# A change to a kernel

A Trainium2 kernel in raw Bass. Each change is traced through the code before it is run; then its result is given, and at the end why.

## The inputs

From the reference program:

~~~python
D_MODEL = 1024
BATCH = 1
SEQ = 512
DEPTH = 2
N_MIXERS = 2
Q_BLOCK = 128
NORM_EPS = 1e-6
FOX_HEADS = 16
FOX_HEAD_DIM = D_MODEL // FOX_HEADS
FOX_WIDTH = FOX_HEADS * FOX_HEAD_DIM
MLA_HEADS = 16
MLA_NOPE_DIM = 64
MLA_ROPE_DIM = 32
MLA_V_DIM = 64
MLA_Q_RANK = 384
MLA_KV_RANK = 256
ROPE_BASE = 10000.0
D_FF = 2816
CONV_WIDTH = 3
N_FOX_LAYERS = (DEPTH + 1) // 2
N_MLA_LAYERS = DEPTH // 2
kernel_name = 'hybrid_fox_mla_convffn_adaln'
_drawn_inputs = setup_inputs
def setup_inputs(seed: int = 0) -> dict:
    key = jax.random.key(seed)
    ks = jax.random.split(key, 20)
    D = D_MODEL
    nrm = jax.random.normal
    f32 = jnp.float32
    x = nrm(ks[0], (BATCH, SEQ, D), f32)
    c = nrm(ks[1], (BATCH, D), f32)
    ada_w = nrm(ks[2], (DEPTH, 2, D, 3 * D), f32) * D ** -0.5
    ada_b = 0.02 * nrm(ks[3], (DEPTH, 2, 3 * D), f32)
    fox_w_in = nrm(ks[4], (N_FOX_LAYERS, D, 3 * FOX_WIDTH + FOX_HEADS), f32) * D ** -0.5
    fox_w_in = fox_w_in.at[..., 3 * FOX_WIDTH:].multiply(0.1)
    fox_b_f = jnp.linspace(2.0, 6.0, FOX_HEADS, dtype=f32)[None, :] + 0.1 * nrm(ks[5], (N_FOX_LAYERS, FOX_HEADS), f32)
    fox_w_o = nrm(ks[6], (N_FOX_LAYERS, FOX_WIDTH, D), f32) * FOX_WIDTH ** -0.5
    mla_w_a = nrm(ks[7], (N_MLA_LAYERS, D, MLA_Q_RANK + MLA_KV_RANK + MLA_ROPE_DIM), f32) * D ** -0.5
    mla_g_q = 1.0 + 0.02 * nrm(ks[8], (N_MLA_LAYERS, MLA_Q_RANK), f32)
    mla_g_kv = 1.0 + 0.02 * nrm(ks[9], (N_MLA_LAYERS, MLA_KV_RANK), f32)
    mla_w_uq = nrm(ks[10], (N_MLA_LAYERS, MLA_Q_RANK, MLA_HEADS * (MLA_NOPE_DIM + MLA_ROPE_DIM)), f32) * MLA_Q_RANK ** -0.5
    mla_w_ukv = nrm(ks[11], (N_MLA_LAYERS, MLA_KV_RANK, MLA_HEADS * (MLA_NOPE_DIM + MLA_V_DIM)), f32) * MLA_KV_RANK ** -0.5
    mla_w_o = nrm(ks[12], (N_MLA_LAYERS, MLA_HEADS * MLA_V_DIM, D), f32) * (MLA_HEADS * MLA_V_DIM) ** -0.5
    ffn_w_in = nrm(ks[13], (DEPTH, D, 2 * D_FF), f32) * D ** -0.5
    ffn_conv_w = nrm(ks[14], (DEPTH, CONV_WIDTH, 2 * D_FF), f32) * CONV_WIDTH ** -0.5
    ffn_conv_b = 0.02 * nrm(ks[15], (DEPTH, 2 * D_FF), f32)
    ffn_w_out = nrm(ks[16], (DEPTH, D_FF, D), f32) * D_FF ** -0.5
    final_g = 1.0 + 0.02 * nrm(ks[17], (D,), f32)
    return {'x': x, 'c': c, 'ada_w': ada_w, 'ada_b': ada_b,
            'fox_w_in': fox_w_in, 'fox_b_f': fox_b_f, 'fox_w_o': fox_w_o,
            'mla_w_a': mla_w_a, 'mla_g_q': mla_g_q, 'mla_g_kv': mla_g_kv,
            'mla_w_uq': mla_w_uq, 'mla_w_ukv': mla_w_ukv, 'mla_w_o': mla_w_o,
            'ffn_w_in': ffn_w_in, 'ffn_conv_w': ffn_conv_w, 'ffn_conv_b': ffn_conv_b,
            'ffn_w_out': ffn_w_out, 'final_g': final_g}
def setup_inputs(seed=0):
    import zlib
    import numpy as np
    out = dict(_drawn_inputs(seed))
    spreads = {}
    factors = {'mla_g_q': 8.0, 'mla_g_kv': 8.0, 'ffn_conv_b': 3.645, 'final_g': 2.886}
    for name, (base, spread) in spreads.items():
        noise = np.random.default_rng([zlib.crc32(name.encode()), seed]).standard_normal(out[name].shape)
        drawn = base * np.exp(spread * noise) if base else spread * noise
        out[name] = jnp.asarray(drawn.astype(out[name].dtype))
    for name, factor in factors.items():
        out[name] = (out[name] * factor).astype(out[name].dtype)
    return out
~~~

## The kernel

This version passes the check below. Parts that the changes do not touch are left out, as marked.

~~~python
from contextlib import ExitStack
import numpy as np
import concourse.bass as bass
from concourse import mybir
F32 = mybir.dt.float32
F32R = mybir.dt.float32r
BF16 = mybir.dt.bfloat16
ALU = mybir.AluOpType
ACT = mybir.ActivationFunctionType
AX = mybir.AxisListType
P = 128
D = 1024
DT = D // P
S = 512
QB = S // P
HEADS = 16
HD = 64
PAIRS = HEADS // 2
ROPE = 32
MQ = HD + ROPE
QR, KVR = 384, 256
QRT, KVRT = QR // P, KVR // P
FF = 2816
FFT = FF // P
DOWN_K = (8, 7, 7)
SUBS = 4
MODT = 3 * DT
# ... lines 28 to 35 left out
C_MA = C_DOWN0 + 3 * DT
C_KR = C_MA + QRT + KVRT
C_MLA = C_KR + 1
C_MLAO = C_MLA + 2 * HEADS
C_UP1 = C_MLAO + DT
C_DOWN1 = C_UP1 + 2 * FFT
C_END = C_DOWN1 + 3 * DT
C_UP, C_DOWN = (C_UP0, C_UP1), (C_DOWN0, C_DOWN1)
# ... lines 44 to 46 left out
T_DOWN0 = T_UP0 + 2 * FFT
T_MA = T_DOWN0 + DT
T_KR = T_MA + QRT + KVRT
T_MLA = T_KR + 1
T_MLAO = T_MLA + 2 * HEADS
T_UP1 = T_MLAO + DT
T_DOWN1 = T_UP1 + 2 * FFT
T_UP, T_DOWN = (T_UP0, T_UP1), (T_DOWN0, T_DOWN1)
U_FOX, U_MLA = 0, HEADS * QB
FOX_TR = 2 * QB + 1
MLA_TR = QB + 1
R_FOX = 0
R_MLA = R_FOX + FOX_TR * PAIRS
# ... lines 60 to 66 left out
GW = D // QB
GT = GW // P
GK = AW // D
BLOCKS = 4
BW = D // BLOCKS
BT = BW // P
# ... lines 73 to 86 left out
MLA_FILL = (0, 3, 7, 11, 15, 18, 21, 33, 33)
OUT_SUM = {5: 1}
# ... lines 89 to 94 stand in the diff
V_GQ = V_GF + DT
V_GKV = V_GQ + QRT
V_ROWS = V_GKV + KVRT
# ... lines 98 to 110 left out
def build(nc, x, c, ada_w, ada_b, fox_w_in, fox_b_f, fox_w_o, mla_w_a, mla_g_q, mla_g_kv,
          mla_w_uq, mla_w_ukv, mla_w_o, ffn_w_in, ffn_conv_w, ffn_conv_b, ffn_w_out, final_g,
          rope, out):
    with ExitStack() as ctx:
        def sb(name, shape, dt):
            return ctx.enter_context(nc.sbuf_tensor(name, shape, dt))
        def sem(name):
            return ctx.enter_context(nc.semaphore(name))
# ... lines 119 to 124 left out
        hh = sb("hh", [P, DT, S], F32R)
        hl = sb("hl", [P, DT, S], F32R)
        gh = sb("gh", [P, FFT * S], F32R)
        gl = sb("gl", [P, FFT * S], F32R)
        raw = sb("raw", [P, 2, DT, P], F32)
        wh = sb("wh", [P, 2, DT, P], F32R)
        wl = sb("wl", [P, 2, DT, P], F32R)
        tmp = sb("tmp", [P, 6, S], F32)
        ssq = sb("ssq", [P, S], F32)
# ... lines 134 to 141 left out
        ones = sb("ones", [P, P], F32)
        inv_n = sb("inv_n", [P, 3], F32)
        cols = sb("cols", [P, V_ROWS], F32)
        conv = sb("conv", [P, 2, 4, 2 * FFT], F32)
        mod = sb("mod", [P, SUBS, MODT], F32)
        csil = sb("csil", [P, DT], F32)
        eps = sb("eps", [P, 1], F32)
# ... lines 149 to 154 stand in the diff
        rsum = sb("rsum", [P, 8], F32)
        rinv = sb("rinv", [P, 8], F32)
        def bank(name):
            return ctx.enter_context(nc.psum_tensor(name, [P, S], F32))
        PJ = [bank(f"pj{i}") for i in range(2)]
        SC = [bank(f"sc{i}") for i in range(2)]
        TR = [bank(f"tr{i}") for i in range(2)]
# ... lines 162 to 167 stand in the diff
            return g[:, (13 + 2 * par) * S:(14 + 2 * par) * S]
        def k_tile(g, par):
# ... lines 170 to 187 left out
        def tr_at(u):
            return u if u == 0 else u + 1
# ... lines 190 to 199 left out
        def ccol(l, tap, f):
            return conv[:, l, tap, f:f + 1] if isinstance(f, int) else conv[:, l, tap, bass.ds(f, 1)]
# ... lines 202 to 204 left out
        F_PSUM = OV[0]
        hpre = [tmp[:, 2 + i, :] for i in range(2)]
# ... lines 207 to 217 left out
        def mla_v(x):
            return (x + 4) // MLA_TR
        raw_in = [sem(f"raw_in{i}") for i in range(2)]
        w_hi = sem("w_hi")
        w_lo = sem("w_lo")
# ... lines 223 to 228 stand in the diff
        rope_in = sem("rope_in")
        consts = sem("consts")
# ... lines 231 to 256 left out
        mod_ok = sem("mod_ok")
        sil = sem("sil")
        sq = sem("sq")
        ssq_s = sem("ssq_s")
# ... lines 261 to 265 left out
        h_hi = sem("h_hi")
        h_lo = sem("h_lo")
        cn_pre = sem("cn_pre")
        cn_hi = sem("cn_hi")
        cn_lo = sem("cn_lo")
# ... lines 271 to 287 left out
        silu_s = sem("silu_s")
# ... lines 289 to 313 left out
        def landed(n0, i, per):
            return slot_count(n0) if not per else i * (slot_count(n0 + per) - slot_count(n0)) + slot_count(n0)
# ... lines 316 to 391 left out
                def up(i, j):
                    slot_free(i * 2 + (C_UP[l] + j))
                    c0 = i * P + j * FF
                    load(C_UP[l] + j, DT, ffn_w_in[l][:, c0:c0 + P] if isinstance(i, int) else
                         ffn_w_in[l][:, bass.ds(c0, P)])
# ... lines 397 to 479 left out
        def _(act):
            def split(n0, i=0, per=0):
                kt = chunk_k(n0)
                n = i * per + n0
                act.wait_ge(raw_in[n0 % 2], landed(n0, i, per))
                if per or n0 >= 2:
                    act.wait_ge(mm, n - 1)
                act.activation(wh[:, n0 % 2, 0:kt, :], raw[:, n0 % 2, 0:kt, :], ACT.Copy).then_inc(w_hi, 1)
            def sqrt_table(n):
                act.activation(early[:, n:n + 1], eps[:, 0:1], ACT.Sqrt)
            def norm(n):
# ... lines 491 to 493 left out
                act.activation(stat[:, 0, :], OV[0][:, 0:QB], ACT.Sqrt, bias=eps[:, 0:1]).then_inc(dev, 1)
            def modulated(k):
                act.wait_ge(mod_ok, k)
                for kt in range(DT):
# ... lines 498 to 504 stand in the diff
                    act.wait_ge(block_cols, b - 1)
                act.activation(block_row_sb(b), block_psum(b), ACT.Copy).then_inc(block_sb, 1)
            act.wait_ge(cols_t, 1)
            act.activation(cols[:, :], TR[0][:, 0:V_ROWS], ACT.Copy).then_inc(cols_r, 1)
            act.wait_ge(cols_r, 1)
            act.activation(csil[:, :], cols[:, V_C:V_C + DT], ACT.Silu).then_inc(sil, 1)
# ... lines 511 to 592 left out
            def turned(h, b, r, bk):
                act.wait_ge(tr_r, r + 1)
                act.activation(pt32(h, b), TR[bk][:, 0:(b + 1) * P].rearrange("p (k q) -> p k q", q=P), ACT.Copy
                               ).then_inc(p_out, 1)
# ... lines 597 to 620 left out
            def split_after(n0, i, per, nxt):
                act.wait_ge(mm, i * per + (n0 + 1))
                if nxt is None:
                    split(n0 + 2, i, per)
                else:
                    split(nxt + n0 + 2)
# ... lines 627 to 633 left out
                fox_step(last, w, w < 4, 6 * last)
            def latents_hi(n, done):
# ... lines 636 to 648 stand in the diff
                        residual(i * 2 + j, i * 2 + (T + j), norm_n, j)
                    split_after(C + j, i, 2, nxt)
                    if nxt is None or j == 0:
                        residual(i * 2 + j, i * 2 + (T + j), norm_n, j)
# ... lines 653 to 663 left out
            def mlp(l, norm_n):
                C, T = C_UP[l], T_UP[l]
                def pair(i, par, nxt):
                    m = i * 2 + par
                    for side, y in ((0, tmp[:, par, :]), (1, tmp[:, 2 + par, :])):
                        j = 2 * par + side
                        split_after(C + j, i, 4, nxt)
                        f = m + side * FFT
                        act.activation(y, PJ[(T + j) % 2][:, :], ACT.Identity, bias=ccol(l, 3, f),
                                       scale=ccol(l, 2, f)).then_inc(ev_a, 1)
                    act.wait_ge(ev_d, i * 4 + (T + 2 * par + 1))
                    act.activation(tmp[:, par, :], tmp[:, par, :], ACT.Silu).then_inc(silu_s, 1)
                if l == 0:
                    act.activation(early[:, 7:8], eps[:, 0:1], ACT.Silu)
                    for i in range(UP_FLAT):
                        for par in range(2):
                            pair(i, par, None)
# ... lines 681 to 687 stand in the diff
                for par in range(2):
                    pair(FFT // 2 - 1, par, 4 * (FFT // 2 - 1))
# ... lines 690 to 695 stand in the diff
                        if final:
                            sqrt_table(norm_n)
                            residual(i * 2 + 1, i * 2 + (T + 1), norm_n, 1)
                        if nxt is not None and C + nxt + j + 2 >= C_END:
                            act.wait_ge(mm, C + nxt + j + 1)
# ... lines 701 to 713 left out
            dense(C_FOXO, T_FOXO, 1)
            norm(1)
# ... lines 716 to 728 stand in the diff
                    latents_hi(KVRT, 0)
            norm(N_CQ)
            act.activation(early[:, 7:8], eps[:, 0:1], ACT.Exp)
            latents_hi(QRT, KVRT)
            split(C_KR + 2)
            act.wait_ge(kr, 2)
            act.activation(k32(0)[MQ:P, :], k32(0)[HD:MQ, :], ACT.Copy).then_inc(ev_a, 1)
            def mla_nope(n_q, par):
                act.wait_ge(mm, n_q + 1)
                act.activation(q32(par)[0:HD, :], PJ[T_MLA % 2][0:HD, :], ACT.Copy, scale=MLA_SCALE
                               ).then_inc(ev_a, 1)
            def mla_take_v(n_kv):
                act.wait_ge(mm, n_kv + 1)
                act.activation(vT[0:HD, :], PJ[(T_MLA + 1) % 2][HD:P, :], ACT.Copy).then_inc(ev_a, 1)
            split_after(C_MLA, 0, 0, 0)
            mla_nope(C_MLA, 0)
            split_after(C_MLA + 1, 0, 0, 0)
            mla_take_v(C_MLA + 1)
            def mla_step(t, s, fill, nxt):
                j, b = s // QB, s % QB
# ... lines 749 to 761 stand in the diff
                    pair_take(t + (s // QB // 2 - 1), PAIRS)
                if fill and b == 1:
                    mla_nope(t * 4 + n0, 1 - j)
                if fill and b == 3:
                    act.wait_ge(tr_r, R + (MLA_TR * j + 2))
# ... lines 767 to 772 left out
            with act.Fori(1, last) as t:
                for s in range(8):
                    mla_step(t, s, True, None)
            for s in range(12):
# ... lines 777 to 783 stand in the diff
                for t in range(QB):
                    act.wait_ge(fin_t, QB * f + t + 1)
                    act.activation(xs[t][:, f * S:(f + 1) * S], SC[t % 2][:, :], ACT.Copy).then_inc(fin_e, 1)
        @block.vector
        def _(dve):
            def f32(ap):
                return ap.bitcast(F32)
            def split(n0, i=0, per=0):
                kt = chunk_k(n0)
                dve.wait_ge(w_hi, i * per + (n0 + 1))
                dve.tensor_tensor(wl[:, n0 % 2, 0:kt, :], raw[:, n0 % 2, 0:kt, :],
                                  f32(wh[:, n0 % 2, 0:kt, :]), ALU.subtract).then_inc(w_lo, 1)
            def split_after(n0, i, per, nxt):
                if nxt is None:
                    split(n0 + 2, i, per)
                elif nxt + n0 + 2 < C_END:
                    split(nxt + n0 + 2)
# ... lines 801 to 823 left out
            def ada_step(p):
# ... lines 825 to 828 left out
                for t in range(GK if is_gate else 1):
                    w, was = [ada_tiles(q)[:, t, :] if is_gate else ada_w_sb[:, q % 2, :] for q in (p, p - 1)]
                    c_col = csil[:, g * GK + t:g * GK + t + 1] if is_gate else csil[:, g:g + 1]
                    if g:
                        ins = dve.scalar_tensor_tensor(out=w, in0=w, scalar=c_col, in1=was, op0=ALU.mult, op1=ALU.add)
                    else:
                        ins = dve.tensor_scalar(w, w, c_col, None, ALU.mult)
# ... lines 836 to 841 left out
            def block_shift_scale(b):
                both = mod[:, 0, 0:2 * DT].rearrange("p (s t) -> p s t", s=2)[:, :, b * BT:(b + 1) * BT]
                dve.wait_ge(block_cols, b + 1)
                dve.tensor_tensor(both, block_turned(b).rearrange("p (s t) -> p s t", s=2),
                                  cols[:, V_B:V_B + 2 * DT].rearrange("p (s t) -> p s t", s=2)[:, :, b * BT:(b + 1) * BT],
                                  ALU.add).then_inc(block_pre, 1)
# ... lines 848 to 862 stand in the diff
                            block_shift_scale(1)
# ... lines 864 to 867 left out
                    if kt >= 2:
                        dve.wait_ge(h_lo, DT * k + kt - 1)
                    dve.scalar_tensor_tensor(out=hpre[kt % 2], in0=xT[:, kt, :],
                                             scalar=mod[:, k, DT + kt:DT + kt + 1], in1=OV[1][:, :],
# ... lines 872 to 878 stand in the diff
                dve.wait_ge(ssq_s, kt + 1)
                dve.tensor_tensor(ssq[:, :], ssq[:, :], sqb[kt % 2], ALU.add).then_inc(ssq_s, 1)
            norm(0)
            dve.wait_ge(consts, 6)
            dve.tensor_tensor(pick[:, :], ident[:, 0:P:HD], ident[:, HD // 2:P:HD], ALU.add).then_inc(pick_ok, 1)
            block_shift_scale(0)
            dve.wait_ge(f_hi, 1)
            dve.tensor_tensor(f_wl[:, :, :], f_raw[:, :, :], f32(f_wh[:, :, :]), ALU.subtract).then_inc(f_lo, 1)
# ... lines 887 to 971 left out
            def xtile(m):
                return xT[:, m, :] if isinstance(m, int) else xT[:, bass.ds(m, 1), :]
            def residual(m, j, tile_n, bk, k, norm_n):
                add(m, bk, k)
                square_add(m, j, tile_n, norm_n)
            def add(m, bk, k):
                g = mod[:, k, 2 * DT + m:2 * DT + m + 1] if isinstance(m, int) else \
# ... lines 979 to 984 stand in the diff
                dve.wait_ge(ev_a, tile_n + 1)
                dve.wait_ge(ssq_s, m + (SSQ_END[norm_n - 1] + 1))
                dve.tensor_tensor(ssq[:, :], ssq[:, :], sqb[j % 2], ALU.add).then_inc(ssq_s, 1)
# ... lines 988 to 993 stand in the diff
                    add(i * 2 + j, (T + j) % 2, k)
# ... lines 995 to 1001 stand in the diff
                        if n in ADA_OUT:
                            ada_step(ADA_OUT[n])
                else:
                    for j in range(2):
                        step(0, j, None, j == 0)
                    with dve.Fori(1, DT // 2 - 1) as i:
                        for j in range(2):
                            step(i, j, None)
                for j in range(2):
# ... lines 1011 to 1024 stand in the diff
                        dve.wait_ge(tap, i * 4 + (2 * FFT * l + j + 1))
                        dve.scalar_tensor_tensor(out=y[:, 2:S], in0=bk[:, 0:S - 2], scalar=ccol(l, 0, f),
                                                 in1=y[:, 2:S], op0=ALU.mult, op1=ALU.add).then_inc(ev_d, 1)
                        if side == 0 and l == 0 and isinstance(i, int) and ADA_END[1] <= UP_ADA + m < ADA_END[4]:
                            ada_step(UP_ADA + m)
                    dve.wait_ge(silu_s, m + (FFT * l + 1))
                    dve.wait_ge(ev_d, i * 4 + (T + 2 * par + 2))
                    dve.tensor_tensor(tile(gh, m), yg, yv, ALU.mult).then_inc(g_hi, 1)
                    dve.wait_ge(g_hi, m + (FFT * l + 1))
                    dve.tensor_tensor(yv, yg, yv, ALU.mult).then_inc(gate_s, 1)
# ... lines 1035 to 1041 stand in the diff
                    for i in range(UP_FLAT):
                        for par in range(2):
                            pair(i, par, None)
                            if 4 * i + 2 * par - 4 in UP_SUM:
                                rows_add(UP_SUM[4 * i + 2 * par - 4])
                for par in range(2):
# ... lines 1048 to 1056 stand in the diff
                            dve.wait_ge(mm, i * 6 + (C + j + 1))
# ... lines 1058 to 1063 stand in the diff
                                ada_step(DOWN_ADA[c0])
                            if c0 == 1:
# ... lines 1066 to 1068 left out
                dve.memset(ssq[:, :], 0.0).then_inc(ssq_s, 1)
# ... lines 1070 to 1079 left out
            shift_scale(1)
            norm(1)
# ... lines 1082 to 1114 stand in the diff
                    dve.wait_ge(ev_d, T_MA + KVRT)
                    latents_pre(KVRT, N_CKV, V_GKV)
                    latents_lo(KVRT, 0)
            norm(N_CQ)
# ... lines 1119 to 1125 stand in the diff
            dve.tensor_tensor(kt[0:ROPE, :], bk[HD:MQ, :], rope_sb[HD:MQ, :], ALU.mult).then_inc(kr, 1)
            dve.tensor_tensor(rope_sb[0:ROPE, :], bk[MQ:P, :], rope_sb[MQ:P, :], ALU.mult).then_inc(ev_d, 1)
            split(C_KR + 2)
            dve.wait_ge(kr, 1)
            dve.wait_ge(ev_d, T_KR + 1)
            dve.tensor_tensor(k32(0)[HD:MQ, :], kt[0:ROPE, :], rope_sb[0:ROPE, :], ALU.add).then_inc(kr, 1)
            def mla_rotate(n_q, par):
                dve.wait_ge(mm, n_q + 1)
                dve.scalar_tensor_tensor(out=q32(par)[HD:P, :], in0=PJ[T_MLA % 2][HD:P, :], scalar=MLA_SCALE,
                                         in1=rope_sb[HD:P, :], op0=ALU.mult, op1=ALU.mult).then_inc(ev_d, 1)
            def mla_take_k(n_kv, par):
                dve.wait_ge(mm, n_kv + 1)
                dve.tensor_copy(k32(par)[0:HD, :], PJ[(T_MLA + 1) % 2][0:HD, :]).then_inc(ev_d, 1)
            split_after(C_MLA, 0, 0, 0)
            mla_rotate(C_MLA, 0)
            split_after(C_MLA + 1, 0, 0, 0)
            mla_take_k(C_MLA + 1, 0)
            def mla_step(t, s, fill, nxt):
# ... lines 1144 to 1153 stand in the diff
                    normalise(s - 1, t * 8 + (U_MLA + s - 1), (s - 1) % QB)
                if s < 8 and b == 3:
                    dve.wait_ge(tr_r, R + (MLA_TR * j + 2))
                    dve.tensor_copy(v32_half(j), tr_half((R_MLA + MLA_TR * j + 1) % 2)).then_inc(v_out, 1)
                if b == 3 and s != 7 and not (first(t) and s == 3):
                    pair_take(t + (s // QB // 2 - 1), PAIRS)
                if fill and b == 1:
# ... lines 1161 to 1166 stand in the diff
                mla_step(0, s, True, None)
            last = HEADS // 2 - 1
            with dve.Fori(1, last) as t:
                for s in range(8):
                    mla_step(t, s, True, None)
            for s in range(12):
                mla_step(last, s, s < QB, 4 * last)
# ... lines 1174 to 1180 stand in the diff
            for kt in range(DT):
                dve.scalar_tensor_tensor(out=xT[:, kt, :], in0=xT[:, kt, :],
                                         scalar=cols[:, V_GF + kt:V_GF + kt + 1], in1=OV[1][:, :],
                                         op0=ALU.mult, op1=ALU.mult).then_inc(fin, 1)
        @block.tensor
        def _(pe):
            def product(n0, i, per, j0, j1, rh, rl, bank_, start=True, stop=True, low=None):
                s = n0 % 2
                kts = chunk_k(n0)
                if j0 == 0:
                    pe.wait_ge(w_hi, i * per + (n0 + 1))
                    pe.wait_ge(w_lo, i * per + (n0 + 1))
                for j in range(j0, min(j1, 3 * kts)):
                    kt, term = divmod(j, 3)
                    if low is not None and kt == 0:
                        term = (0, 2, 1)[term]
                        if term == 1:
                            pe.wait_ge(h_lo, low)
                    ins = pe.matmul(bank_[:, :], (wl if term == 2 else wh)[:, s, kt, :],
                                    (rl if term == 1 else rh)(kt),
                                    start=start and j == 0, stop=stop and j == 3 * kts - 1)
                    if j == 3 * kts - 1:
                        ins.then_inc(mm, 1)
            def bank_free(tile_n):
                if not isinstance(tile_n, int) or tile_n >= 2:
                    pe.wait_ge(ev_a, tile_n - 1)
                    pe.wait_ge(ev_d, tile_n - 1)
# ... lines 1208 to 1211 left out
            def two_tiles(C, T, h0, lag=4):
                for kt in range(DT + lag):
                    if kt < DT:
                        if kt == 0:
                            bank_free(T)
                            pe.wait_ge(h_hi, h0 + 1)
                        else:
                            pe.wait_ge(h_lo, h0 + kt + 1)
                        product(C, 0, 0, 3 * kt, 3 * kt + 3, h_h, h_l, PJ[T % 2], low=h0 + 1)
                    if kt >= lag:
                        if kt == lag:
                            bank_free(T + 1)
                        product(C + 1, 0, 0, 3 * (kt - lag), 3 * (kt - lag) + 3, h_h, h_l, PJ[(T + 1) % 2])
            def norm(n, col):
                pe.wait_ge(ssq_s, SSQ_END[n])
                for b in range(QB):
                    ins = pe.matmul(OV[0][:, b:b + 1], ssq[:, b * P:(b + 1) * P], inv_n[:, col:col + 1],
                                    start=True, stop=True)
                ins.then_inc(mean, 1)
            def mean_most(n):
                pe.wait_ge(ssq_s, SSQ_END[n])
                for b in range(QB):
                    pe.matmul(OV[0][:, b:b + 1], ssq[:, b * P:(b + 1) * P], inv_n[:, 0:1],
                              start=b == 0, stop=False)
            def mean_last(n, tile_n):
                pe.wait_ge(ev_a, tile_n + 1)
                for b in range(QB):
                    ins = pe.matmul(OV[0][:, b:b + 1], sqb[1][:, b * P:(b + 1) * P], inv_n[:, 0:1],
                                    start=False, stop=b == QB - 1)
                ins.then_inc(mean, 1)
            def norm_over(n, tile_n):
                mean_most(n)
                idle_products(2)
                mean_last(n, tile_n)
# ... lines 1246 to 1251 stand in the diff
            def spread(n):
                pe.wait_ge(rstd, n + 1)
                for b in range(QB):
                    ins = pe.matmul(OV[1][:, b * P:(b + 1) * P], stat[:, 1, b:b + 1].broadcast_to([P, P]),
                                    ident[:, :], start=True, stop=True)
                ins.then_inc(rb, 1)
            def ada_sum(n):
# ... lines 1259 to 1267 left out
                to = OV[1] if n < 2 else SC[1] if is_gate else SC[0]
                for t in range(GK if is_gate else 1):
                    for i in range(QB):
                        if is_gate:
                            ins = pe.matmul(to[32 * i:32 * i + 1, 0:GW], ones[:, 0:1],
                                            ada_tiles(p)[:, t, i * GW:(i + 1) * GW], start=t == 0, stop=t == GK - 1)
                        else:
                            ins = pe.matmul(to[32 * i:32 * i + 1, :], ones[:, 0:1],
# ... lines 1276 to 1514 left out
            def mlp(l):
                def up(i, js):
# ... lines 1517 to 1525 stand in the diff
                    for u in range(2, 2 * FFT):
                        up(u // 4, (u % 4,))
# ... lines 1528 to 1551 left out
                            rows_turn(DOWN_SUM[n - 2])
            turn_gate(0)
# ... lines 1554 to 1574 stand in the diff
                return hl[:, kt, :]
            def ukv_h(kt):
                return ckv_tile(gh, kt)
# ... lines 1578 to 1580 left out
            for kt in range(QRT):
                pe.wait_ge(cn_lo, KVRT + kt + 1)
# ... lines 1583 to 1586 left out
            def mla_step(t, s, fill):
                j, b = s // QB, s % QB
                R = t * (2 * MLA_TR) + R_MLA
                n0 = C_MLA + 2 * (j + 1)
                t0 = t * 4 + (T_MLA + 2 * (j + 1))
                if fill:
                    for w, (a, e, rh, rl) in enumerate(((0, 9, uq_h, uq_l), (9, 15, ukv_h, ukv_l))):
                        lo, hi = max(6 * b, a), min(6 * b + 6, e)
# ... lines 1595 to 1612 left out
                if s < 8 and b == 2:
                    for q in range(QB):
                        ins = pe.transpose(TR[(R_MLA + MLA_TR * j + 1) % 2][:, q * HD:(q + 1) * HD],
# ... lines 1616 to 1623 left out
            for s in range(12):
                mla_step(last, s, s < QB)
# ... lines 1626 to 1632 stand in the diff
            spread(6)
            for f in range(2):
                pe.wait_ge(fin, 4 * (f + 1))
                for t in range(QB):
                    if 4 * f + t >= 2:
                        pe.wait_ge(fin_e, 4 * f + t - 1)
                    for q in range(4):
                        ins = pe.transpose(SC[t % 2][:, q * P:(q + 1) * P], xT[:, 4 * f + q, t * P:(t + 1) * P],
# ... lines 1641 to 1663 left out
~~~

## The check

Each version is built for the chip and then run in the instruction-level simulator with its race detector on. The run must end, and the outputs must be finite and agree with the reference within bounds. A version can fail by a data race, a semaphore race, a deadlock, NaN or inf, wrong values, a read of memory that it has not written, or a refusal by the build. The simulator fills memory that was never written with NaN and refuses most reads of bytes that still belong to an earlier tile.

## Change 1, to the kernel above

~~~diff
--- before.py
+++ after.py
@@ -89,6 +89,9 @@
 FOX_ADA = {(n // 8, n % 8): p for p, n in enumerate((3, 7, 10, 12, 15, 19, 22, 24, 27, 31))}
 FOX_ADA_LOAD = {(0, 5): 2, (1, 2): 3, (1, 3): 4, (1, 5): 5, (2, 2): 6, (2, 5): 7}
 FOXO_ADA_LOAD = {0: 8, 2: 9, 3: 10, 4: 11}
+U0 = {2: 0, 5: DT}
+U_MOD = {2: 2, 5: 3}
+C_SUM = {2: 0, 5: 2 * DT}
 V_C = 0
 V_B = V_C + DT
 V_GF = V_B + SUBS * MODT
@@ -149,6 +152,7 @@
         early = sb("early", [P, 8], F32)
         bf_sb = sb("bf_sb", [HEADS, 1], F32)
         pick = sb("pick", [P, 2], F32)
+        shift_c = sb("shift_c", [P, 2], F32)
         diag = sb("diag", [P, S], F32)
         stat = sb("stat", [P, 2, QB], F32)
         nmax = sb("nmax", [P, 8], F32)
@@ -162,6 +166,18 @@
         OV = [bank(f"ov{i}") for i in range(2)]
         def tile(g, t):
             return g[:, t * S:(t + 1) * S] if isinstance(t, int) else g[:, bass.ds(t * S, S)]
+        def u_tile(n, m, high):
+            if n == 2:
+                g = hh if high else hl
+                return g[:, m, :] if isinstance(m, int) else g[:, bass.ds(m, 1), :]
+            return tile(gh if high else gl, m + DT)
+        def h_tile(k, kt, high):
+            if k == 2:
+                return tile(gh if high else gl, kt)
+            return (hh if high else hl)[:, kt, :]
+        shift_w = diag[:, 0:2 * P].rearrange("p (s q) -> p s q", q=P)
+        def z_tile(j):
+            return tmp[:, 4 + j, :]
         def pt_off(h, kb, b):
             return kb * S + b * P if h == 0 else (QB - kb) * S + (b - kb) * P
         def q_tile(g, par):
@@ -223,6 +239,14 @@
         mm = sem("mm")
         ev_a = sem("ev_a")
         ev_d = sem("ev_d")
+        u_hi = sem("u_hi")
+        u_lo = sem("u_lo")
+        z_t = sem("z_t")
+        z_s = sem("z_s")
+        z_c = sem("z_c")
+        c_acc = sem("c_acc")
+        c_p = sem("c_p")
+        c_s = sem("c_s")
         vec_in = sem("vec_in")
         conv_in = sem("conv_in")
         rest_in = sem("rest_in")
@@ -498,7 +522,25 @@
                     high(k, kt)
             def high(k, kt):
                 act.wait_ge(pre, DT * k + kt + 1)
-                act.activation(hh[:, kt, :], hpre[kt % 2], ACT.Identity, bias=mod[:, k, kt:kt + 1]).then_inc(h_hi, 1)
+                act.activation(h_tile(k, kt, True), hpre[kt % 2], ACT.Identity, bias=mod[:, k, kt:kt + 1]).then_inc(h_hi, 1)
+            def z_take(j, C, T):
+                act.wait_ge(mm, C + j + 1)
+                act.activation(z_tile(j), PJ[(T + j) % 2][:, :], ACT.Copy).then_inc(z_t, 1)
+            def modulated_late(k, n, C, T):
+                act.wait_ge(mod_ok, k)
+                for kt in range(DT):
+                    high(k, kt)
+                    if kt == 2:
+                        z_take(0, C, T)
+                        split(C + 2)
+                z_take(1, C, T)
+                act.wait_ge(c_p, 1 if n == 2 else 2)
+                act.activation(shift_c[:, :], SC[1][:, 0:2], ACT.Copy).then_inc(c_s, 1)
+                split(C + 3)
+            def z_shift(j, n):
+                act.wait_ge(c_s, 1 if n == 2 else 2)
+                act.activation(z_tile(j), z_tile(j), ACT.Identity, bias=shift_c[:, j:j + 1]).then_inc(z_c, 1)
+                act.wait_ge(z_c, (0 if n == 2 else 2) + j + 1)
             def block_take(b):
                 act.wait_ge(block_row, b + 1)
                 if b >= 2:
@@ -636,13 +678,19 @@
                 for j in range(n):
                     act.wait_ge(cn_pre, done + j + 1)
                     act.activation(ckv_tile(gh, j) if n == KVRT else hh[:, j, :],
-                                   tmp[:, QRT + j if n == KVRT else j, :], ACT.Copy).then_inc(cn_hi, 1)
+                                   z_tile(j) if n == KVRT else tmp[:, j, :], ACT.Copy).then_inc(cn_hi, 1)
             def residual(m, tile0, norm_n, j):
                 act.wait_ge(ev_d, tile0 + 1)
                 act.wait_ge(ssq_s, m + SSQ_END[norm_n - 1])
                 src = xT[:, m, :] if isinstance(m, int) else xT[:, bass.ds(m, 1), :]
                 act.activation(sqb[j % 2], src, ACT.Square).then_inc(ev_a, 1)
+                if norm_n in U0:
+                    k = U_MOD[norm_n]
+                    s1 = mod[:, k, DT + m:DT + m + 1] if isinstance(m, int) else mod[:, k, bass.ds(m + DT, 1)]
+                    act.activation(u_tile(norm_n, m, True), src, ACT.Identity, scale=s1).then_inc(u_hi, 1)
             def dense(C, T, norm_n):
+                if norm_n in U0:
+                    act.wait_ge(mod_ok, U_MOD[norm_n])
                 def step(i, j, nxt):
                     if nxt is not None and j == 1:
                         sqrt_table(norm_n)
@@ -681,7 +729,17 @@
                             if 4 * i + 2 * par in UP_SUM:
                                 rows_take(UP_SUM[4 * i + 2 * par])
                 else:
-                    with act.Fori(0, FFT // 2 - 1) as i:
+                    act.activation(early[:, 7:8], eps[:, 0:1], ACT.Silu)
+                    act.wait_ge(h_lo, DT * 4)
+                    for side in range(2):
+                        act.wait_ge(z_s, side + 1)
+                        z_shift(side, 5)
+                        act.activation(tmp[:, 2 * side, :], z_tile(side), ACT.Identity, bias=ccol(l, 3, side * FFT),
+                                       scale=ccol(l, 2, side * FFT)).then_inc(ev_a, 1)
+                    act.wait_ge(ev_d, T + 1)
+                    act.activation(tmp[:, 0, :], tmp[:, 0, :], ACT.Silu).then_inc(silu_s, 1)
+                    pair(0, 1, None)
+                    with act.Fori(1, FFT // 2 - 1) as i:
                         act.activation(early[:, 7:8], eps[:, 0:1], ACT.Silu)
                         for par in range(2):
                             pair(i, par, None)
@@ -690,6 +748,8 @@
                     if l == 0 and par == 1:
                         rows_take(UP_SUM[2 * FFT - 2])
                 C, T = C_DOWN[l], T_DOWN[l]
+                if norm_n in U0:
+                    act.wait_ge(mod_ok, U_MOD[norm_n])
                 def down(i, nxt):
                     for j in range(6):
                         final = nxt is not None and j == 5
@@ -716,13 +776,20 @@
             modulated(1)
             mlp(0, 2)
             norm(2)
-            modulated(2)
+            modulated_late(2, 2, C_MA, T_MA)
             for j in range(QRT + KVRT):
-                act.wait_ge(mm, C_MA + j + 1)
-                split(C_MA + j + 2)
+                if j >= KVRT:
+                    act.wait_ge(mm, C_MA + j + 1)
+                    split(C_MA + j + 2)
+                else:
+                    if j == 0:
+                        act.wait_ge(h_lo, DT * 3)
+                    act.wait_ge(ev_d, T_MA + j + 1)
+                    z_shift(j, 2)
                 if j:
                     act.wait_ge(ssq_s, SSQ_END[N_CKV - 1] + j + 1 + (1 if j > KVRT else 0))
-                act.activation(tmp[:, 5, :], PJ[(T_MA + j) % 2][:, :], ACT.Square).then_inc(ev_a, 1)
+                act.activation(tmp[:, 3, :], z_tile(j) if j < KVRT else PJ[(T_MA + j) % 2][:, :], ACT.Square
+                               ).then_inc(ev_a, 1)
                 if j == KVRT:
                     norm(N_CKV)
                 if j == KVRT + 1:
@@ -749,13 +816,13 @@
                 R = t * (2 * MLA_TR) + R_MLA
                 n0 = C_MLA + 2 * (j + 1)
                 v = turned_unit(t, s)
+                if v is not None and v < 8:
+                    r = MLA_TR * (v // QB) + tr_at(v % QB)
+                    turned(v // QB % 2, v % QB, R + r, (R_MLA + r) % 2)
                 if fill and b == 2:
                     split_after(n0, t, 4, nxt)
                 if fill and b == 3 and nxt is None:
                     split_after(n0 + 1, t, 4, nxt)
-                if v is not None and v < 8:
-                    r = MLA_TR * (v // QB) + tr_at(v % QB)
-                    turned(v // QB % 2, v % QB, R + r, (R_MLA + r) % 2)
                 if s < 8:
                     exp(s, t * 8 + (U_MLA + s), b)
                 if b == 3 and s != 7 and not (first(t) and s == 3):
@@ -777,7 +844,7 @@
                 mla_step(last, s, s < QB, 4 * last)
             dense(C_MLAO, T_MLAO, 5)
             norm(5)
-            modulated(3)
+            modulated_late(3, 5, C_UP1, T_UP1)
             mlp(1, 6)
             norm(6)
             for f in range(2):
@@ -848,15 +915,19 @@
                 scale = mod[:, 0, DT + b * BT:DT + (b + 1) * BT]
                 dve.wait_ge(block_pre, b + 1)
                 dve.tensor_scalar(scale, scale, 1.0, None, ALU.add).then_inc(block_ok, 1)
-            def modulated(k, norm_n):
+            def modulated(k, norm_n, late=None):
                 if k:
                     dve.wait_ge(mod_ok, k)
                 dve.wait_ge(rb, norm_n + 1)
                 def low(kt):
                     dve.wait_ge(h_hi, DT * k + kt + 1)
-                    dve.scalar_tensor_tensor(out=hl[:, kt, :], in0=hpre[kt % 2], scalar=mod[:, k, kt:kt + 1],
-                                             in1=f32(hh[:, kt, :]), op0=ALU.add, op1=ALU.subtract
+                    dve.scalar_tensor_tensor(out=h_tile(k, kt, False), in0=hpre[kt % 2], scalar=mod[:, k, kt:kt + 1],
+                                             in1=f32(h_tile(k, kt, True)), op0=ALU.add, op1=ALU.subtract
                                              ).then_inc(h_lo, 1)
+                def scaled(j):
+                    dve.wait_ge(z_t, (0 if k == 2 else 2) + j + 1)
+                    dve.tensor_tensor(z_tile(j), z_tile(j), OV[1][:, :], ALU.mult
+                                      ).then_inc(ev_d if k == 2 else z_s, 1)
                 for kt in range(DT):
                     if k == 0 and kt in (0, 2, 4, 6):
                         if kt == 0:
@@ -872,7 +943,14 @@
                                              op0=ALU.mult, op1=ALU.mult).then_inc(pre, 1)
                     if kt and (k or kt not in (4, 6)):
                         low(kt - 1)
+                    if late is not None:
+                        if kt == 3:
+                            split(late + 2)
                 low(DT - 1)
+                if late is not None:
+                    scaled(0)
+                    scaled(1)
+                    split(late + 3)
             dve.memset(ssq[:, :], 0.0).then_inc(ssq_s, 1)
             for kt in range(DT):
                 dve.wait_ge(sq, kt + 1)
@@ -979,6 +1057,24 @@
                     mod[:, k, bass.ds(m + 2 * DT, 1)]
                 dve.scalar_tensor_tensor(out=xtile(m), in0=PJ[bk][:, :], scalar=g, in1=xtile(m),
                                          op0=ALU.mult, op1=ALU.add).then_inc(ev_d, 1)
+            def u_low(m, norm_n):
+                k = U_MOD[norm_n]
+                s1 = mod[:, k, DT + m:DT + m + 1] if isinstance(m, int) else mod[:, k, bass.ds(m + DT, 1)]
+                dve.wait_ge(u_hi, m + (U0[norm_n] + 1))
+                dve.scalar_tensor_tensor(out=u_tile(norm_n, m, False), in0=xtile(m), scalar=s1,
+                                         in1=f32(u_tile(norm_n, m, True)), op0=ALU.mult, op1=ALU.subtract
+                                         ).then_inc(u_lo, 1)
+            def shift_sum(n0, side, norm_n):
+                k, c0 = U_MOD[norm_n], C_SUM[norm_n] + side * DT
+                dve.wait_ge(raw_in[n0 % 2], landed(n0, 0, 0))
+                for kt in range(DT):
+                    w, col, to = raw[:, n0 % 2, kt, :], mod[:, k, kt:kt + 1], shift_w[:, side, :]
+                    if kt:
+                        dve.wait_ge(c_acc, c0 + kt)
+                        ins = dve.scalar_tensor_tensor(out=to, in0=w, scalar=col, in1=to, op0=ALU.mult, op1=ALU.add)
+                    else:
+                        ins = dve.tensor_scalar(to, w, col, None, ALU.mult)
+                    ins.then_inc(c_acc, 1)
             def square_add(m, j, tile_n, norm_n):
                 if isinstance(m, int) and m == DT - 1:
                     return
@@ -988,6 +1084,8 @@
             def dense(C, T, k, norm_n):
                 def step(i, j, nxt, ahead=False):
                     late = ahead or (nxt is not None and j == 1)
+                    if nxt is not None and j == 0 and norm_n in U0:
+                        shift_sum(C + DT, 0, norm_n)
                     if not late:
                         split_after(C + j, i, 2, nxt)
                     dve.wait_ge(mm, i * 2 + (C + j + 1))
@@ -995,7 +1093,13 @@
                     if late:
                         split_after(C + j, i, 2, nxt)
                     square_add(i * 2 + j, j, i * 2 + (T + j), norm_n)
+                    if norm_n in U0:
+                        u_low(i * 2 + j, norm_n)
+                        if nxt is not None and j == 0:
+                            shift_sum(C + DT + 1, 1, norm_n)
                 dve.memset(ssq[:, :], 0.0).then_inc(ssq_s, 1)
+                if norm_n in U0:
+                    dve.wait_ge(mod_ok, U_MOD[norm_n])
                 if C == C_FOXO:
                     for n in range(DT - 2):
                         step(n // 2, n % 2, None, n == 0)
@@ -1011,14 +1115,15 @@
                     step(DT // 2 - 1, j, DT - 2)
             def mlp(l, k, norm_n):
                 C, T = C_UP[l], T_UP[l]
-                def pair(i, par, nxt):
+                def pair(i, par, nxt, scaled=False):
                     m = i * 2 + par
                     yg, yv = tmp[:, par, :], tmp[:, 2 + par, :]
                     for side, y in ((0, yg), (1, yv)):
                         j = 2 * par + side
-                        bk = PJ[(T + j) % 2]
+                        bk = z_tile(side) if scaled else PJ[(T + j) % 2]
                         f = m + side * FFT
-                        split_after(C + j, i, 4, nxt)
+                        if not scaled:
+                            split_after(C + j, i, 4, nxt)
                         dve.wait_ge(ev_a, i * 4 + (T + j + 1))
                         dve.scalar_tensor_tensor(out=y[:, 1:S], in0=bk[:, 0:S - 1], scalar=ccol(l, 1, f),
                                                  in1=y[:, 1:S], op0=ALU.mult, op1=ALU.add).then_inc(tap, 1)
@@ -1035,7 +1140,9 @@
                     dve.wait_ge(gate_s, m + (FFT * l + 1))
                     dve.tensor_tensor(tile(gl, m), yv, f32(tile(gh, m)), ALU.subtract).then_inc(g_lo, 1)
                 if l:
-                    with dve.Fori(0, FFT // 2 - 1) as i:
+                    pair(0, 0, None, True)
+                    pair(0, 1, None)
+                    with dve.Fori(1, FFT // 2 - 1) as i:
                         for par in range(2):
                             pair(i, par, None)
                 else:
@@ -1048,9 +1155,13 @@
                     pair(FFT // 2 - 1, par, 4 * (FFT // 2 - 1))
                 C, T = C_DOWN[l], T_DOWN[l]
                 dve.wait_ge(gate_ok, k + 1)
+                if norm_n in U0:
+                    dve.wait_ge(mod_ok, U_MOD[norm_n])
                 def down(i, nxt):
                     for j in range(6):
                         final = nxt is not None and j == 5
+                        if nxt is not None and j == 4 and norm_n in U0:
+                            shift_sum(C + 3 * DT, 0, norm_n)
                         if not final:
                             split_after(C + j, i, 6, nxt)
                         if j % 3 == 2:
@@ -1058,6 +1169,10 @@
                             residual(i * 2 + j // 3, j // 3, i * 2 + (T + j // 3), (T + j // 3) % 2, k, norm_n)
                         if final:
                             split_after(C + j, i, 6, nxt)
+                        if j % 3 == 2 and norm_n in U0:
+                            u_low(i * 2 + j // 3, norm_n)
+                        if nxt is not None and j == 4 and norm_n in U0:
+                            shift_sum(C + 3 * DT + 1, 1, norm_n)
                         if l == 0:
                             c0 = (nxt or 6 * i) + j
                             if c0 in DOWN_ADA:
@@ -1082,33 +1197,35 @@
             modulated(1, 1)
             mlp(0, 1, 2)
             norm(2)
-            modulated(2, 2)
+            modulated(2, 2, C_MA)
             s0 = SSQ_END[N_CKV - 1]
             dve.wait_ge(rope_in, 16)
             dve.memset(ssq[:, :], 0.0).then_inc(ssq_s, 1)
+            def latent(n, j):
+                return z_tile(j) if n == KVRT else tmp[:, j, :]
             def latents_pre(n, norm_n, gcol):
-                first_ = QRT if n == KVRT else 0
                 dve.wait_ge(rb, norm_n + 1)
                 for j in range(n):
-                    dve.scalar_tensor_tensor(out=tmp[:, first_ + j, :], in0=tmp[:, first_ + j, :],
+                    dve.scalar_tensor_tensor(out=latent(n, j), in0=latent(n, j),
                                              scalar=cols[:, gcol + j:gcol + j + 1], in1=OV[1][:, :],
                                              op0=ALU.mult, op1=ALU.mult).then_inc(cn_pre, 1)
             def latents_lo(n, done):
-                first_ = QRT if n == KVRT else 0
                 for j in range(n):
                     to, hi = (ckv_tile(gl, j), ckv_tile(gh, j)) if n == KVRT else (hl[:, j, :], hh[:, j, :])
                     dve.wait_ge(cn_hi, done + j + 1)
-                    dve.tensor_tensor(to, tmp[:, first_ + j, :], f32(hi), ALU.subtract).then_inc(cn_lo, 1)
+                    dve.tensor_tensor(to, latent(n, j), f32(hi), ALU.subtract).then_inc(cn_lo, 1)
             for j in range(QRT + KVRT):
                 bk = PJ[(T_MA + j) % 2]
-                split(C_MA + j + 2)
+                if j >= KVRT:
+                    split(C_MA + j + 2)
                 dve.wait_ge(ev_a, T_MA + j + 1)
-                dve.tensor_copy(tmp[:, QRT + j if j < KVRT else j - KVRT, :], bk[:, :]).then_inc(ev_d, 1)
+                if j >= KVRT:
+                    dve.tensor_copy(tmp[:, j - KVRT, :], bk[:, :]).then_inc(ev_d, 1)
                 if j == KVRT:
                     dve.wait_ge(mean, N_CKV + 1)
                     dve.memset(ssq[:, :], 0.0).then_inc(ssq_s, 1)
                 dve.wait_ge(ssq_s, s0 + j + 1 + (1 if j >= KVRT else 0))
-                dve.tensor_tensor(ssq[:, :], ssq[:, :], tmp[:, 5, :], ALU.add).then_inc(ssq_s, 1)
+                dve.tensor_tensor(ssq[:, :], ssq[:, :], tmp[:, 3, :], ALU.add).then_inc(ssq_s, 1)
                 if j == KVRT:
                     norm(N_CKV)
                 if j == KVRT + 1:
@@ -1119,7 +1236,7 @@
             dve.wait_ge(ev_d, T_KR)
             latents_pre(QRT, N_CQ, V_GQ)
             latents_lo(QRT, KVRT)
-            kt = tmp[:, 5, :]
+            kt = tmp[:, 3, :]
             bk = PJ[T_KR % 2]
             dve.wait_ge(mm, C_KR + 1)
             dve.wait_ge(ssq_s, SSQ_END[N_CQ])
@@ -1144,10 +1261,6 @@
                 j, b = s // QB, s % QB
                 R = t * (2 * MLA_TR) + R_MLA
                 n0 = C_MLA + 2 * (j + 1)
-                if fill and b == 2:
-                    split_after(n0, t, 4, nxt)
-                if fill and b == 3 and nxt is None:
-                    split_after(n0 + 1, t, 4, nxt)
                 if s < 8:
                     maximum(s, t * 8 + (U_MLA + s), b)
                 if s <= 8 and (s or not first(t)):
@@ -1161,6 +1274,9 @@
                     mla_rotate(t * 4 + n0, 1 - j)
                 if fill and b == 2:
                     mla_take_k(t * 4 + (n0 + 1), 1 - j)
+                    split_after(n0, t, 4, nxt)
+                if fill and b == 3 and nxt is None:
+                    split_after(n0 + 1, t, 4, nxt)
                 if nxt is not None and s == 8:
                     split(C_MLAO + 1)
             for s in range(8):
@@ -1174,7 +1290,7 @@
             dve.wait_ge(gate_ok, 3)
             dense(C_MLAO, T_MLAO, 2, 5)
             norm(5)
-            modulated(3, 5)
+            modulated(3, 5, C_UP1)
             mlp(1, 3, 6)
             norm(6)
             dve.wait_ge(rb, N_FINAL + 1)
@@ -1246,6 +1362,28 @@
                 idle_products(3)
                 spread(n)
                 idle_products(5)
+            def norm_late(n, tile_n, C, T):
+                def u_h(kt):
+                    return u_tile(n, kt, True)
+                def u_l(kt):
+                    return u_tile(n, kt, False)
+                def part(j, a, e):
+                    for kt in range(a, e):
+                        pe.wait_ge(u_lo, U0[n] + kt + 1)
+                        product(C + j, 0, 0, 3 * kt, 3 * kt + 3, u_h, u_l, PJ[(T + j) % 2])
+                mean_most(n)
+                bank_free(T)
+                part(0, 0, 2)
+                mean_last(n, tile_n)
+                part(0, 2, 4)
+                spread(n)
+                pe.wait_ge(c_acc, C_SUM[n] + 2 * DT)
+                for side in range(2):
+                    ins = pe.matmul(SC[1][:, side:side + 1], shift_w[:, side, :], ones[:, 0:1], start=True, stop=True)
+                ins.then_inc(c_p, 1)
+                part(0, 4, DT)
+                bank_free(T + 1)
+                part(1, 0, DT)
             def idle_products(count):
                 for _ in range(count):
                     pe.matmul(SC[0][:, :], sel[:, 0, :], sel[:, 0:QB, :], start=True, stop=True)
@@ -1517,9 +1655,15 @@
                     for j in js:
                         bank_free(i * 4 + (T_UP[l] + j))
                         product(C_UP[l] + j, i, 4, 0, 3 * DT, h_h, h_l, PJ[(T_UP[l] + j) % 2])
-                two_tiles(C_UP[l], T_UP[l], DT * (2 * l + 1))
+                if l == 0:
+                    two_tiles(C_UP[l], T_UP[l], DT * (2 * l + 1))
                 if l:
-                    up(0, (2, 3))
+                    pe.wait_ge(z_t, 3)
+                    for kt in range(DT):
+                        pe.wait_ge(h_lo, DT * 3 + kt + 1)
+                        product(C_UP[l] + 2, 0, 0, 3 * kt, 3 * kt + 3, h_h, h_l, PJ[T_UP[l] % 2])
+                    pe.wait_ge(z_t, 4)
+                    product(C_UP[l] + 3, 0, 0, 0, 3 * DT, h_h, h_l, PJ[(T_UP[l] + 1) % 2])
                     with pe.Fori(1, FFT // 2) as i:
                         up(i, range(4))
                 else:
@@ -1554,21 +1698,30 @@
             dense(C_FOXO, T_FOXO, PAIRS)
             norm_over(1, T_FOXO + DT - 1)
             mlp(0)
-            norm_over(2, T_DOWN0 + DT - 1)
-            two_tiles(C_MA, T_MA, DT * 2)
+            norm_late(2, T_DOWN0 + DT - 1, C_MA, T_MA)
+            def ma_h(kt):
+                return h_tile(2, kt, True)
+            def ma_l(kt):
+                return h_tile(2, kt, False)
             for j in range(2, QRT + KVRT + 1):
-                bank_free(T_MA + j)
+                if j < 4:
+                    pe.wait_ge(z_t, j - 1)
+                else:
+                    bank_free(T_MA + j)
                 half = 12 if C_MA + j == C_KR else 3 * DT
-                product(C_MA + j, 0, 0, 0, half, h_h, h_l, PJ[(T_MA + j) % 2])
+                for kt in range(half // 3):
+                    if j == 2:
+                        pe.wait_ge(h_lo, DT * 2 + kt + 1)
+                    product(C_MA + j, 0, 0, 3 * kt, 3 * kt + 3, ma_h, ma_l, PJ[(T_MA + j) % 2])
                 if j == KVRT:
                     norm(N_CKV, 2)
                 if j == KVRT + 1:
                     spread(N_CKV)
             pe.wait_ge(cn_pre, KVRT)
             norm(N_CQ, 1)
-            product(C_KR, 0, 0, 12, 15, h_h, h_l, PJ[T_KR % 2])
+            product(C_KR, 0, 0, 12, 15, ma_h, ma_l, PJ[T_KR % 2])
             spread(N_CQ)
-            product(C_KR, 0, 0, 15, 3 * DT, h_h, h_l, PJ[T_KR % 2])
+            product(C_KR, 0, 0, 15, 3 * DT, ma_h, ma_l, PJ[T_KR % 2])
             def uq_h(kt):
                 return hh[:, kt, :]
             def uq_l(kt):
@@ -1626,7 +1779,7 @@
                 if s >= QB:
                     out_fill(C_MLAO, T_MLAO, PAIRS, 1, MLA_FILL[s - QB], MLA_FILL[s - QB + 1])
             dense(C_MLAO, T_MLAO, 2 * PAIRS)
-            norm_over(5, T_MLAO + DT - 1)
+            norm_late(5, T_MLAO + DT - 1, C_UP1, T_UP1)
             mlp(1)
             mean_most(6)
             mean_last(6, T_DOWN1 + DT - 1)
~~~

### Trace

1. Diff in order.
 - New tables `U0`, `U_MOD`, `C_SUM`; SBUF `shift_c` of 8 bytes per partition.
 - `u_tile` is hh/hl for n=2 and gh/gl tiles 8..15 for n=5. `h_tile` is gh/gl tiles 0..7 for k=2. `shift_w` aliases diag. `z_tile` is tmp[4], tmp[5].
 - Eight new semaphores.
 - ACT: `high` retargeted, `z_take`, `modulated_late`, `z_shift`; `residual` also writes u; mlp(1) tile pair 0 peeled; the latent loop changed; MLA `turned` moved before the split.
 - DVE: `scaled`, `u_low`, `shift_sum`, peeled pair, latents in tmp[4], tmp[5], square scratch in tmp[3], MLA split moved later.
 - PE: `norm_late`, z_t waits, `ma_h`/`ma_l`.

2. Algebra. u = x*(1+scale), with hi rounded to F32R and lo = x*s1-hi. W^T u times rstd plus W^T shift equals the old W^T h. `shift_sum` forms sum over kt of raw[p,kt,q]*shift[p,kt]. The matmul with `ones[:, 0:1]` sums over p and puts result q on partition q, column side. That is the per-partition bias `shift_c[:, j:j+1]`. Operands are fp32 and SC[1] is written by PE only, so legality holds.

3. Is `mod` ready for u? Both engines wait `mod_ok` at U_MOD before the down or dense loop. For n=2 this is now before DVE's down(0), and `ada_step`s run inside down, as do three unseen lines after `if c0 == 1`. If shift/scale 2 were finished only there, DVE would wait on itself. Printed facts: FOX and FOXO load steps through 11, and up runs `ADA_END[1] <= UP_ADA + m < ADA_END[4]`. With order gate0, ss1, gate1, ss2, ss3, sum 3 ends before sum 4, whose take fits `UP_SUM[2 * FFT - 2]`. `gate_ok` at k+1 before down agrees. The tables and `rows_add` are left out, so this is consistent but not proved.

4. Does shift_sum find raw intact? For down, nxt=18: j=3 splits C+23; j=4 runs shift_sum(C+24), splits C+24, then shift_sum(C+25); j=5 splits C+25. Each sum waits `raw_in` for its chunk and precedes that chunk's w_lo, which gates the slot's reload. For MLAO, nxt=6: j=0 sums C+8 before splitting it and C+9 at the end; j=1 splits C+9. C+24 is C_MA and C_MLAO+8 is C_UP1. c_acc bases 0, 8, 16, 24 match 8 increments per side, so PE's waits 16 and 32 are exact.

5. u buffers. At n=2, hh/hl were last read by up products. Residual waits ev_d of a down tile, after mm, so those reads ended. At n=5, gh/gl 8..15 are written after MLAO chunk 0 completes, which follows all attention products on PE's queue; MATMULs complete in program order, per the Trainium skill's TensorE page. The tiles `dense(C_MLAO)` itself reads are in unseen lines.

6. PE in norm_late(2). It needs ssq, u_lo 1..2 and the C_MA split (made at j=4), then `mean_last`, u_lo 3..4, rstd, c_acc 16, then u_lo 5..8 and mm=C_MA+1. `bank_free(T + 1)` waits for the evacuation of tile T-1. None of these needs ACT's late work. Does ACT's `z_take(0)` inside the high loop then block? It waits C_MA+1, which PE reaches unaided.

7. Interleave of modulated. ACT: high 0,1,2, take 0, split C+2 (mm >= C+1). DVE: pre 3, low 2, split C+2, waiting w_hi from ACT. ACT then takes high 3, whose pre is already issued. Last trip: low 7, scaled 0 (z_t 1), scaled 1 (z_t 2, taken after high 7), split C+3. ACT copies SC[1] after c_p and splits C+3 with mm >= C+2. The cycle is absent.

8. MA tiles. PE j=2 waits z_t 1, j=3 waits z_t 2, so each PJ bank is free. j=4 waits ev_a and ev_d at T_MA+3, the j=2 evacuation. scaled gives ev_d two increments and Square gives ev_a two, so totals are unchanged. ACT's in-place shift waits ev_d and c_s, and z_c before Square.

9. tmp[3] is hpre[1]. ACT waits h_lo 24, so low 7 has read it. At j=1 it waits ssq_s s0+2, after DVE's first add. At j=2 it waits s0+3: memset plus two adds. Later `kt` in tmp[3] follows ev_a of all squares. tmp[4], tmp[5] hold ckv until cn_lo, with cq in tmp[0..2], hence no overlap.

10. gh/gl 0..7 now hold h until C_KR. `latents_hi(KVRT, 0)` writes `ckv_tile(gh, j)` earlier; its line is left out. k32(0) follows kr 2, which follows mm C_KR+1. An overlap with 0..7 would race, but no printed line shows one.

11. n=5 and mlp(1). z_t reaches 3 and 4, z_s 1 and 2, c_s 2, z_c 3 and 4. ACT waits h_lo 32 before writing tmp[2], which is hpre[0]. It makes tmp[0], tmp[2] and ev_a T+1, T+2. DVE's scaled pair reads z_tile after those and gives ev_d T+1, T+2. Silu waits T+1 as before. pair(0,1) splits C+4, C+5, since C+2, C+3 were split in the late step. PE's i=1, j=0 waits T+3, the evacuation of tile T+2; a middle trip i=5 uses 4i+T-1, and on ACT and DVE the last keeps its peeled form. Counts agree.

12. SC[1] for c_p. At n=2 gate sums used it and `rows_turn` follows the take, though those waits are unseen. At n=5 scores are long consumed. shift_w in diag at n=5: PE's earlier read precedes mm values DVE has since waited on.

13. MLA move. PE finishes n0 in b=1 and n0+1 in b=2 (terms 12..15), so `mla_take_k` needs no new split. ACT's turned waits on PE transposes, which need chunks already split. Chunk n0+2 is first needed at the next b=0, n0+3 at b=1. DVE's split waits w_hi, issued by ACT before exp(s), and nothing earlier in DVE's step needs that split.

14. Dynamic shapes: u_tile(5) gives [P, S] against [P, 1, S]. The add already pairs `xtile(m)` with `PJ[bk][:, :]` in a loop, and element counts match.

15. Forecast: no printed fault appears. The riskiest access is DVE's early `mod_ok` read for u in down(0), closed by `dve.wait_ge(mod_ok, U_MOD[norm_n])` if sum 3 lands in up. The next is h in gh 0..7 beside ckv_tile. A pass is expected.

Verdict before the run: it passes the check (chance of passing: 80 in 100).

### Result

The version passed the check. It also gave the right result on a Trainium2 chip.

## Why change 1 passed

A near version failed with a data race:

~~~text
RaceCondition: Single-core race (core 0)
WRITE(raw) without proper synchronization with prior op READ(raw) which is DVE instruction #652, but this WRITE is only synchronized with DVE instructions through #651. The current op is SDMA packets on HWDGE queue of SP (qSPDynamicHW) engines 0,1,2,3,4,5,6,7,8,9,10,11,12,13,14,15 (#178 on engine 0).
[cut]
~~~

From that version to this one:

~~~diff
--- before.py
+++ after.py
@@ -1085,4 +1085,6 @@
                 def step(i, j, nxt, ahead=False):
                     late = ahead or (nxt is not None and j == 1)
+                    if nxt is not None and j == 0 and norm_n in U0:
+                        shift_sum(C + DT, 0, norm_n)
                     if not late:
                         split_after(C + j, i, 2, nxt)
@@ -1095,5 +1097,4 @@
                         u_low(i * 2 + j, norm_n)
                         if nxt is not None and j == 0:
-                            shift_sum(C + DT, 0, norm_n)
                             shift_sum(C + DT + 1, 1, norm_n)
                 dve.memset(ssq[:, :], 0.0).then_inc(ssq_s, 1)
@@ -1160,4 +1161,6 @@
                     for j in range(6):
                         final = nxt is not None and j == 5
+                        if nxt is not None and j == 4 and norm_n in U0:
+                            shift_sum(C + 3 * DT, 0, norm_n)
                         if not final:
                             split_after(C + j, i, 6, nxt)
@@ -1170,5 +1173,4 @@
                             u_low(i * 2 + j // 3, norm_n)
                         if nxt is not None and j == 4 and norm_n in U0:
-                            shift_sum(C + 3 * DT, 0, norm_n)
                             shift_sum(C + 3 * DT + 1, 1, norm_n)
                         if l == 0:
~~~

The place that could most easily break is the `raw` slot, which `shift_sum` now reads besides ACT's `split` and DVE's `split`. DVE's `split` ends its read of `raw` with `.then_inc(w_lo, 1)`. The count likely releases the slot to SP's next load, since the body of `slot_free` is left out.

In the down loop's last trip `nxt` is 18, so at j=4 `split_after` splits chunk C+24. That is C + 3 * DT, the chunk that `shift_sum(C + 3 * DT, 0, norm_n)` reads. This version calls the sum before that split. DVE's queue is strict FIFO (skill page), so the eight reads are issued before the subtract that raises `w_lo`.

The near version made the call after `split_after`. Its message says SP's DMA write of `raw` was ordered with DVE only "through #651", while #652 still read `raw`. Likely #651 is the split and #652 the first multiply of the sum: at j=4 no residual stands between them. `c_acc` orders the sum for DVE and PE, not for the load.

`dense` had the same fault with C+8 at j=0, moved likewise. Side 1 (C+25, C+9) was already summed before its split at the next j. The rule is from the code and the message: every read of a slot must precede the increment that frees it.

The trace in hindsight. Step 4 decided it: it places both sums before their chunk's split and ties the reload to `w_lo`. Recounted, splits 23, 24, 25 and 8, 9, and `c_acc` waits 16 and 32, all hold.

Step 10 is false in "k32(0) follows kr 2": DVE's first write of `k32(0)` waits kr 1 and itself raises kr to 2. It still follows mm at C_KR + 1, so nothing changes.

Steps 3, 5, 10 and 12 rested on left-out lines. The passing run shows that no fault came from them, though it does not print the facts: when `mod_ok` rises, which tiles the MLAO products read, where `ckv_tile` lies beside gh/gl 0..7, and the earlier use of SC[1]. Step 15 ranks the `mod_ok` wait as riskiest, while the near run shows the `raw` slot failing.

To carry over. When a change adds another reader of a double-buffered load slot, check that its reads stand before the increment that lets the loader refill the slot; a separate semaphore for the reader's own result does not hold the load back if the loader does not wait for it.
